# A change to a kernel

A Trainium2 kernel in Tile. Each change is traced through the code before it is run; then its result is given, and at the end why.

## The inputs

From the reference program:

~~~python
D_MODEL = 1024
BATCH = 1
SEQ = 256
DEPTH = 2
CTX_LEN = 256
GRID_W = 64
MLA_HEADS = 8
QK_NOPE_DIM = 64
QK_ROPE_DIM = 32
QK_HEAD_DIM = QK_NOPE_DIM + QK_ROPE_DIM
V_HEAD_DIM = 64
Q_LORA_RANK = 256
KV_LORA_RANK = 128
MLA_OUT = MLA_HEADS * V_HEAD_DIM
CONV_DIM = 512
CONV_K = 3
IN_SPLITS = [Q_LORA_RANK,
             Q_LORA_RANK + KV_LORA_RANK,
             Q_LORA_RANK + KV_LORA_RANK + QK_ROPE_DIM,
             Q_LORA_RANK + KV_LORA_RANK + QK_ROPE_DIM + CONV_DIM,
             Q_LORA_RANK + KV_LORA_RANK + QK_ROPE_DIM + 2 * CONV_DIM]
D_IN = Q_LORA_RANK + KV_LORA_RANK + QK_ROPE_DIM + 3 * CONV_DIM
KV_COL_START = Q_LORA_RANK
KV_COL_END = Q_LORA_RANK + KV_LORA_RANK + QK_ROPE_DIM
MIX_WIDTH = MLA_OUT + CONV_DIM
D_FF = 2816
N_MOD = 9
ROPE_BASE = 10000.0
EPS = 1e-6
Q_BLOCK = 128
ATTN_SCALE = 1.0 / math.sqrt(QK_HEAD_DIM)
kernel_name = "hybrid_mla_shortconv_macaron_dit"
_drawn_inputs = setup_inputs
def setup_inputs(seed: int = 0) -> dict:
    key = jax.random.key(seed)
    ks = jax.random.split(key, 20)
    f32 = jnp.float32
    def dense(k, shape, fan_in, gain=1.0):
        return jax.random.normal(k, shape, f32) * (gain * fan_in ** -0.5)
    def gains(k, shape):
        return 1.0 + 0.05 * jax.random.normal(k, shape, f32)
    return {
        "x": jax.random.normal(ks[0], (BATCH, SEQ, D_MODEL), f32),
        "c": jax.random.normal(ks[1], (BATCH, D_MODEL), f32),
        "ctx": jax.random.normal(ks[2], (BATCH, CTX_LEN, D_MODEL), f32),
        "c_ctx": jax.random.normal(ks[3], (D_MODEL,), f32),
        "w_ada": dense(ks[4], (DEPTH, D_MODEL, N_MOD * D_MODEL), D_MODEL, 0.5),
        "b_ada": 0.01 * jax.random.normal(ks[5], (DEPTH, N_MOD * D_MODEL), f32),
        "norm_w": gains(ks[6], (DEPTH, 3, D_MODEL)),
        "w_ffn1_in": dense(ks[7], (DEPTH, D_MODEL, 2 * D_FF), D_MODEL),
        "w_ffn1_out": dense(ks[8], (DEPTH, D_FF, D_MODEL), D_FF),
        "w_ffn2_in": dense(ks[9], (DEPTH, D_MODEL, 2 * D_FF), D_MODEL),
        "w_ffn2_out": dense(ks[10], (DEPTH, D_FF, D_MODEL), D_FF),
        "w_in": dense(ks[11], (DEPTH, D_MODEL, D_IN), D_MODEL),
        "q_norm_w": gains(ks[12], (DEPTH, Q_LORA_RANK)),
        "kv_norm_w": gains(ks[13], (DEPTH, KV_LORA_RANK)),
        "w_uq": dense(ks[14], (DEPTH, Q_LORA_RANK, MLA_HEADS * QK_HEAD_DIM), Q_LORA_RANK),
        "w_ukv": dense(ks[15], (DEPTH, KV_LORA_RANK, MLA_HEADS * (QK_NOPE_DIM + V_HEAD_DIM)), KV_LORA_RANK),
        "conv_w": dense(ks[16], (DEPTH, CONV_K, CONV_DIM), CONV_K),
        "w_out": dense(ks[17], (DEPTH, MIX_WIDTH, D_MODEL), MIX_WIDTH),
        "final_norm_w": gains(ks[18], (D_MODEL,)),
    }
def setup_inputs(seed=0):
    import zlib
    import numpy as np
    out = dict(_drawn_inputs(seed))
    spreads = {}
    factors = {'ctx': 3.66, 'b_ada': 3.235, 'q_norm_w': 8.0, 'kv_norm_w': 8.0}
    for name, (base, spread) in spreads.items():
        noise = np.random.default_rng([zlib.crc32(name.encode()), seed]).standard_normal(out[name].shape)
        drawn = base * np.exp(spread * noise) if base else spread * noise
        out[name] = __import__('jax').numpy.asarray(drawn.astype(out[name].dtype))
    for name, factor in factors.items():
        out[name] = (out[name] * factor).astype(out[name].dtype)
    return out
~~~

## The kernel

This version passes the check below.

~~~python
import math
from contextlib import ExitStack, nullcontext
import numpy as np
import concourse.bass as bass
import concourse.tile as tile
from concourse import mybir
from concourse._compat import with_exitstack
from concourse.masks import make_identity
F32 = mybir.dt.float32
F32R = mybir.dt.float32r
AF = mybir.ActivationFunctionType
ALU = mybir.AluOpType
AX = mybir.AxisListType
PSUM = bass.MemoryType.PSUM
P = 128
D = 1024
NKT = D // P
T = 256
TT = 2 * T
DEPTH = 2
HEADS = 8
NOPE = 64
ROPE = 32
QKD = NOPE + ROPE
VD = 64
QR = 256
KVR = 128
CONV = 512
DFF = 2816
NPAIR = DFF // P
HALF = NPAIR // 2
NMOD = 9
EPS = 1e-6
GRID_W = 64
ROPE_BASE = 10000.0
WCH = 1024
BUFS = {"h": 8, "a1": 4, "a2": 4, "a3": 4, "g": 3, "kq": 4, "wraw": 3, "whi": 5, "wlo": 5}
TBUFS = {"tmp": 2, "pr": 4, "cv": 2, "qf": 2}
HID = ("a1", "a2", "a3")
FILL = (0.9, 1.6)
AHEAD = (28, 32)
SKEW = 3
SKEW_IN = 1
NMM = 4
BURST = (5.0, 4.0)
KEYS_AT = (0, 1)
TAIL = 3
POOLED = 4
LAG = 2
NAHEAD = 2
EARLY = 6
LEAD = 1
EARLY_AT = (1, 1, 2, 2, 3, 3)
NT1 = 3
PACE = (1.75, 1.0, 1.4, 0.9)
@with_exitstack
def tile_kernel(ctx: ExitStack, tc: tile.TileContext, xT, ctxT, cT, cR, w_ada, b_ada, norm_w,
                f1i, f1o, f2i, f2o, f2r, w_in, qn_w, kvn_w, w_uq, w_ukv, conv_w, w_out, fin_w,
                qtab, out):
    nc = tc.nc
    def pool(name, bufs, **kw):
        return ctx.enter_context(tc.tile_pool(name=name, bufs=bufs, **kw))
    const = pool("const", 1)
    xp = pool("xp", 1)
    sp = pool("sp", 4)
    wp = pool("wp", 2)
    tp = pool("tp", 2)
    small = pool("small", 2)
    psm = pool("psm", NMM, space=PSUM)
    psn = pool("psn", 8 - NMM, space=PSUM)
    def slot(tag, name, shape=(P, WCH), dtype=F32):
        return sp.tile(list(shape), dtype, tag=tag, name=name, bufs=BUFS[tag])
    def pair(tag, name):
        t = slot(tag, name, (P, 2, TT), F32R)
        return t[:, 0, :], t[:, 1, :]
    def row(tag, name):
        return tp.tile([P, TT], F32, tag=tag, name=name, bufs=TBUFS[tag])
    def f32(ap):
        return ap.bitcast(F32)
    urgent = []
    def load(dst, src):
        with tc.issue_after(urgent[-1].ins) if urgent else nullcontext():
            return nc.sync.dma_start(dst, src)
    ident = const.tile([P, P], F32, name="ident")
    make_identity(nc, ident)
    mean_col = {}
    for n in (D, QR, KVR):
        mean_col[n] = const.tile([P, 1], F32, name=f"mean{n}")
        nc.vector.memset(mean_col[n], 1.0 / n)
    mhalf = const.tile([P, 4], F32, name="mhalf")
    nc.vector.memset(mhalf, -0.5)
    sel = const.tile([P, 2], F32, name="sel")
    nc.vector.tensor_copy(sel, ident[:, 0:2])
    for j in range(1, 4):
        nc.vector.tensor_tensor(sel, sel, ident[:, 32 * j:32 * j + 2], ALU.add)
    c_sb = const.tile([P, NKT, 2], F32, name="c_sb")
    nc.sync.dma_start(c_sb, cT)
    sc_pad = slot("g", "sc_pad")[:, 0:NKT * 32].rearrange("p (k c) -> p k c", c=32)
    nc.gpsimd.memset(sc_pad, 0.0)
    nc.scalar.activation(sc_pad[:, :, 0:2], c_sb, AF.Silu)
    scb = const.tile([P, 2, D], F32, name="scb")
    nw = const.tile([P, DEPTH, 3, NKT], F32, name="nw")
    ba = const.tile([P, DEPTH, NMOD, NKT], F32, name="ba")
    qnw = const.tile([P, DEPTH, 2], F32, name="qnw")
    kvnw = const.tile([P, DEPTH], F32, name="kvnw")
    cw = const.tile([P, DEPTH, 4, 3], F32, name="cw")
    qtb = const.tile([P, TT], F32, name="qtb")
    Xall = xp.tile([P, NKT, TT], F32, name="X")
    X = [Xall[:, m, :] for m in range(NKT)]
    first = [[const.tile([P, 2], F32, name=f"first{m}_{ct}") for ct in range(NKT)] for m in range(2)]
    def ada_first(ct):
        bank = psn.tile([P, TT], F32, tag="psn", name="psa")
        ps = bank[:, 0:T].rearrange("p (m c) -> p m c", c=P)
        for m in range(2):
            wt = slot(HID[m], "waf")
            waf = load(wt, w_ada[0, m, ct])
            for kt in (0, 2, 4, 6, 1, 3, 5, 7):
                j = kt // 2
                nc.tensor.matmul(ps[32 * j:32 * j + 32, m, :], sc_pad[:, kt, :], wt[:, kt * P:(kt + 1) * P],
                                 start=(kt % 2 == 0), stop=(kt % 2 == 1), tile_position=(0, 32 * j))
        st = row("cv", "ast")[:, 0:T].rearrange("p (m c) -> p m c", c=P)
        nc.scalar.copy(st, ps)
        return waf, st, bank[:, T:T + 4].rearrange("p (m c) -> p m c", c=2)
    def ada_first_end(ct, st, pt):
        for m in range(2):
            nc.tensor.matmul(pt[:, m, :], st[:, m, :], sel, start=True, stop=True)
        nc.vector.tensor_scalar_add(first[0][ct], pt[:, 0, :], ba[:, 0, 0, ct:ct + 1])
        md = first[1][ct]
        nc.vector.tensor_scalar(md, pt[:, 1, :], ba[:, 0, 1, ct:ct + 1], 1.0, ALU.add, ALU.add)
        nc.vector.tensor_scalar_mul(md, md, nw[:, 0, 0, ct:ct + 1])
    mods = [[None if (d, m) < (0, 2) else const.tile([P, 2, NKT], F32, name=f"mod{d}_{m}")
             for m in range(NMOD)] for d in range(DEPTH)]
    def needed(d, m):
        return [1] if d == DEPTH - 1 and m >= 5 else [0, 1]
    def ada_chunk(d, m, ct):
        wt = slot("g", "wa")
        load(wt, w_ada[d, m, ct])
        md = mods[d][m]
        for s in needed(d, m):
            junk = slot("g", "junk")
            nc.vector.scalar_tensor_tensor(junk, wt, 1.0, scb[:, s, :], ALU.mult, ALU.mult,
                                           accum_out=md[:, s, ct:ct + 1])
        if ct == NKT - 1:
            for s in needed(d, m):
                nc.vector.tensor_tensor(md[:, s, :], md[:, s, :], ba[:, d, m, :], ALU.add)
                if m % 3 == 1:
                    nc.vector.scalar_tensor_tensor(md[:, s, :], md[:, s, :], 1.0, nw[:, d, m // 3, :],
                                                   ALU.add, ALU.mult)
                if m in (2, 8):
                    nc.vector.tensor_scalar_mul(md[:, s, :], md[:, s, :], 0.5)
    def mod(d, m, s, kt):
        return first[m][kt][:, s:s + 1] if (d, m) < (0, 2) else mods[d][m][:, s, kt:kt + 1]
    ada_queue = [(d, m, ct) for d in range(DEPTH) for m in range(NMOD) for ct in range(NKT) if (d, m) >= (0, 2)]
    ada_due = [0.0]
    def ada(n, after):
        ada_due[0] += n
        while ada_due[0] >= 1:
            ada_due[0] -= 1
            if ada_queue:
                with tc.issue_after(after.ins):
                    ada_chunk(*ada_queue.pop(0))
    def ada_until(d, m):
        while ada_queue and ada_queue[0][:2] <= (d, m):
            ada_chunk(*ada_queue.pop(0))
    turn, pooled = [0], [False]
    def wload(src, n, tags=("whi", "wlo"), by=None):
        raw = slot("wraw", "wraw")[:, :n]
        load(raw, src)
        if by is not None:
            nc.vector.tensor_tensor(raw, raw, by, ALU.mult)
        w = [slot(t, "w" + p, dtype=F32R)[:, :n] for t, p in zip(tags, ("hi", "lo"))]
        turn[0] += 1
        if not (pooled[0] and turn[0] % POOLED == 0):
            split(*w, raw)
            return w
        nc.scalar.copy(w[0], raw)
        for a in range(0, n, TT):
            c = slice(a, a + TT)
            nc.gpsimd.tensor_tensor(w[1][:, c], raw[:, c], f32(w[0][:, c]), ALU.subtract)
        return w
    last_mm = [None]
    def mm3(ps, w, x, start, stop):
        nc.tensor.matmul(ps, w[0], x[0], start=start, stop=False)
        nc.tensor.matmul(ps, w[0], x[1], start=False, stop=False)
        last_mm[0] = nc.tensor.matmul(ps, w[1], x[0], start=False, stop=stop)
        return last_mm[0]
    def split(hi, lo, src, eng=nc.vector):
        nc.scalar.copy(hi, src)
        return eng.tensor_tensor(lo, src, f32(hi), ALU.subtract)
    def rstd(sqs, n_mean, ncols, name):
        nt = ncols // P
        ss = psn.tile([P, 4], F32, tag="psn", name="psn_s")
        for t in range(nt):
            for i, sq in enumerate(sqs):
                nc.tensor.matmul(ss[:, t:t + 1], sq[:, t * P:(t + 1) * P], mean_col[n_mean],
                                 start=(i == 0), stop=(i == len(sqs) - 1))
        v = small.tile([P, 4], F32, tag="v", name="v")
        nc.vector.tensor_scalar_add(v[:, :nt], ss[:, :nt], EPS)
        r = small.tile([P, 4], F32, tag="r", name="r")
        nc.gpsimd.tensor_tensor(r[:, :nt], v[:, :nt], mhalf[:, :nt], ALU.pow)
        R = psn.tile([P, TT], F32, tag="psn", name="psn_r")
        for t in range(nt):
            nc.tensor.matmul(R[:, t * P:(t + 1) * P], r[:, t:t + 1].broadcast_to([P, P]), ident, start=True, stop=True)
        return R[:, :ncols]
    class Norm:
        def __init__(self, d, i, streams):
            self.d, self.i, self.streams = d, i, streams
            self.acc = {s: small.tile([P, T], F32, tag=f"acc{s}", name=f"acc{s}", bufs=1) for s in streams}
            self.sums = {s: [self.acc[s]] for s in streams}
            self.H = None
            self.AX = []
        def ahead(self, m, s):
            hi, lo = pair(("a3", "kq")[m % 2], "ax")
            split(hi[:, 0:4], lo[:, 0:4], mod(self.d, 3 * self.i, s, m).broadcast_to([P, 4]))
            a, x = mod(self.d, 3 * self.i + 1, s, m), X[m][:, s * T:(s + 1) * T]
            nc.scalar.activation(hi[:, 4:4 + T], x, AF.Copy, scale=a)
            nc.vector.scalar_tensor_tensor(lo[:, 4:4 + T], x, a, f32(hi[:, 4:4 + T]), ALU.mult, ALU.subtract)
            self.AX.append((hi, lo))
        def add(self, m, s):
            xs = X[m][:, s * T:(s + 1) * T]
            if m == 0:
                nc.scalar.activation(self.acc[s], xs, AF.Square)
                return
            sq = small.tile([P, T], F32, tag="sq", name="sq")
            nc.scalar.activation(sq, xs, AF.Square)
            if m == NKT - 1 and len(self.streams) == 1:
                self.sums[s].append(sq)
            else:
                nc.vector.tensor_tensor(self.acc[s], self.acc[s], sq, ALU.add)
        def finish(self, s):
            R = rstd(self.sums[s], D, T, "n")
            if self.AX:
                self.R = row("qf", "R")[:, :T]
                nc.scalar.copy(self.R, R)
            for kt in range(NKT):
                self.apply(s, R, kt)
        def apply(self, s, R, kt):
            d, i, cs = self.d, self.i, slice(s * T, (s + 1) * T)
            x = X[kt][:, cs]
            if self.H is None:
                self.H = [pair("h", "h") for _ in range(NKT)]
            hi, lo = (h[:, cs] for h in self.H[kt])
            t1 = small.tile([P, T], F32, tag="t1", name="t1", bufs=NT1)
            nc.vector.scalar_tensor_tensor(t1, x, mod(d, 3 * i + 1, s, kt), R, ALU.mult, ALU.mult)
            nc.scalar.activation(hi, t1, AF.Identity, bias=mod(d, 3 * i, s, kt))
            nc.vector.scalar_tensor_tensor(lo, t1, mod(d, 3 * i, s, kt), f32(hi), ALU.add, ALU.subtract)
    def spans(streams, apart):
        if apart:
            return [(s * T, (s + 1) * T) for s in streams]
        return [(streams[0] * T, (streams[-1] + 1) * T)]
    def product(ps, w, xs, c, first=True, last=True):
        for k, x in enumerate(xs):
            mm3(ps, [v[:, k * P:(k + 1) * P] for v in w], [v[:, c[0]:c[1]] for v in x],
                first and k == 0, last and k == len(xs) - 1)
    def mmtile(c):
        return psm.tile([P, TT], F32, tag="mm", name="mm")[:, :c[1] - c[0]]
    def into_x(d, gate, streams, src, xs, nxt, pace=0):
        n = len(xs)
        held = {}
        if nxt is not None and nxt.d < DEPTH and len(streams) == 1:
            ada_until(nxt.d, 3 * nxt.i + 1)
        def block(b):
            i = b // NKT
            if i not in held:
                held[i] = wload(src(i), WCH)
            return [v[:, b % NKT * P:(b % NKT + 1) * P] for v in held[i]]
        for ms in (range(0, NKT - SKEW), range(NKT - SKEW, NKT)):
            apart = nxt is not None and ms.stop == NKT
            if apart and nxt.d < DEPTH:
                ada_until(nxt.d, 3 * nxt.i + 1)
            for c in spans(streams, apart):
                for m in ms:
                    pt = mmtile(c)
                    for k in range(n):
                        mm3(pt, block(m * n + k), [v[:, c[0]:c[1]] for v in xs[k]], k == 0, k == n - 1)
                    for s in streams:
                        if c[0] <= s * T < c[1]:
                            xm = X[m][:, s * T:(s + 1) * T]
                            end = nc.vector.scalar_tensor_tensor(xm, pt[:, s * T - c[0]:(s + 1) * T - c[0]],
                                                                 mod(d, gate, s, m), xm, ALU.mult, ALU.add)
                            if nxt is not None:
                                nxt.add(m, s)
                                if nxt.d < DEPTH and len(streams) == 1:
                                    nxt.ahead(m, s)
                    if not apart:
                        ada(0.7 * pace, end)
                if apart:
                    nxt.finish(c[0] // T)
    def gated(d, wi, j, nrm, streams):
        H = nrm.H
        done = [early.pop(0) for _ in range(2)] if early else None
        if not done:
            w = [wload(wi[d, j, gu], WCH) for gu in range(2)]
        hid = pair(HID[j % HALF % 3], "hid")
        if nrm.AX and j < NAHEAD:
            ps = [psn.tile([P, TT], F32, tag="psn", name="psf") if j == 0 else mmtile((0, TT)) for _ in range(2)]
            wb = small.tile([P, 2], F32, tag="wb", name="wb")
            f = []
            for gu in range(2):
                product(ps[gu][:, 0:T + 4], w[gu], nrm.AX, (0, T + 4))
                nc.scalar.copy(wb[:, gu:gu + 1], ps[gu][:, 0:1])
                f.append(row("pr", "f")[:, 0:T])
                nc.vector.tensor_tensor(f[gu], ps[gu][:, 4:4 + T], nrm.R, ALU.mult)
            nc.scalar.activation(f[0], f[0], AF.Silu, bias=wb[:, 0:1])
            nc.vector.scalar_tensor_tensor(f[1], f[1], wb[:, 1:2], f[0], ALU.add, ALU.mult)
            return hid, split(*[x[:, T:TT] for x in hid], f[1])
        for c in spans(streams, j < SKEW_IN and not done):
            ps = done or [mmtile(c) for _ in range(2)]
            if not done:
                for gu in range(2):
                    product(ps[gu], w[gu], H, c)
            sg = row("pr", "sg")[:, :c[1] - c[0]]
            nc.scalar.activation(sg, ps[0], AF.Silu)
            nc.vector.tensor_tensor(sg, sg, ps[1], ALU.mult)
            end = split(*[x[:, c[0]:c[1]] for x in hid], sg)
        return hid, end
    def ffn(d, wi, wo, gate, nrm, streams, nxt, pace):
        for half in range(2):
            hid = []
            for jj in range(HALF):
                x, end = gated(d, wi, half * HALF + jj, nrm, streams)
                hid.append(x)
                ada(pace, end)
            ada_until(d, gate)
            into_x(d, gate, streams, lambda i: wo[d, half, i], hid, nxt if half else None, pace)
    def ffn_end(d, wi, wr, gate, nrm):
        ada_until(d, gate)
        parts = [(tt, h) for tt in range(2) for h in range(2)]
        gb = slot("g", "gb")
        fwb = slot("g", "fwb")
        load(fwb, fin_w.broadcast_to([P, D]))
        xt, acc = {}, {}
        def spread(h, after):
            ps = mmtile((0, TT))
            for k in range(4):
                with tc.issue_after(after.ins):
                    nc.tensor.matmul(ps[:, k * P:(k + 1) * P], mod(d, gate, 1, 4 * h + k).broadcast_to([P, P]), ident,
                                     start=True, stop=True)
            nc.scalar.copy(gb[:, h * TT:(h + 1) * TT], ps)
        def turn_x(part, tag, after):
            tt, h = part
            ps = mmtile((0, TT))
            for k in range(4):
                with tc.issue_after(after.ins):
                    nc.tensor.transpose(ps[:, k * P:(k + 1) * P], X[4 * h + k][:, T + tt * P:T + (tt + 1) * P], ident)
            xt[part] = row(tag, "xt")
            nc.scalar.copy(xt[part], ps)
        def gather(part, k, x, w):
            tt, h = part
            ps = acc[part]
            cs, fs = slice(T + tt * P, T + (tt + 1) * P), slice(h * TT, (h + 1) * TT)
            end = mm3(ps, [v[:, cs] for v in x], [v[:, fs] for v in w], k == 0, k == NPAIR - 1)
            if k == 0 and part == parts[-1]:
                for i in range(4):
                    nc.tensor.matmul(ps[:, i * P:(i + 1) * P], X[4 * h + i][:, cs], ident, start=False, stop=False)
            return end
        hid, w = {}, {}
        for j in range(NPAIR):
            hid[j], end = gated(d, wi, j, nrm, [1])
            if j == 1:
                for h in range(2):
                    spread(h, last_mm[0])
            if j == 2:
                for part in parts:
                    acc[part] = psn.tile([P, TT], F32, tag="psn", name="pse")
            if 6 <= j < 9:
                turn_x(parts[j - 6], ("cv", "cv", "qf")[j - 6], last_mm[0])
            k = j - LAG
            if 0 <= j - 1:
                w[j - 1] = wload(wr[j - 1], WCH, by=gb)
            if 0 <= k < NPAIR - TAIL:
                for part in parts:
                    gather(part, k, hid[k], w[k])
        w[NPAIR - 1] = wload(wr[NPAIR - 1], WCH, by=gb)
        ms = small.tile([P, 4], F32, tag="ms", name="ms", bufs=1)
        z = {}
        for i, part in enumerate(parts):
            tt, h = part
            if i == 0:
                for p in parts[:2]:
                    for k in range(NPAIR - TAIL, NPAIR - 1):
                        gather(p, k, hid[k], w[k])
            with tc.issue_after(end.ins) if tt else nullcontext():
                for k in range(NPAIR - 1 if tt == 0 else NPAIR - TAIL, NPAIR):
                    end = gather(part, k, hid[k], w[k])
            x = acc[part]
            if part in xt:
                x = xt[part]
                nc.vector.tensor_tensor(x, acc[part], x, ALU.add)
            nc.scalar.activation(row("pr", "sqz"), x, AF.Square, scale=1.0 / math.sqrt(D), accum_out=ms[:, i:i + 1])
            z[h] = row("pr", "z") if part not in xt else x
            nc.vector.tensor_tensor(z[h], x, fwb[:, h * TT:(h + 1) * TT], ALU.mult)
            if h == 0:
                nc.vector.tensor_scalar_add(ms[:, i:i + 1], ms[:, i:i + 1], EPS)
                continue
            v = small.tile([P, 4], F32, tag="v", name="v")
            nc.vector.tensor_tensor(v[:, 0:1], ms[:, i:i + 1], ms[:, i - 1:i], ALU.add)
            r = small.tile([P, 4], F32, tag="r", name="r")
            nc.gpsimd.tensor_tensor(r[:, 0:1], v[:, 0:1], mhalf[:, 0:1], ALU.pow)
            nc.scalar.activation(z[0], z[0], AF.Copy, scale=r[:, 0:1])
            nc.vector.tensor_scalar_mul(z[1], z[1], r[:, 0:1])
            for hh, eng in ((0, nc.scalar), (1, nc.sync)):
                eng.dma_start(out[tt * P:(tt + 1) * P, hh * TT:(hh + 1) * TT], z[hh])
    def mixer(d, H, last, nxt):
        pooled[0] = True
        qs = [1] if last else [0, 1]
        q0 = qs[0] * T
        nq = len(qs) * T
        def proj(t):
            w = wload(w_in[d, t], WCH)
            pt = mmtile((q0, TT))
            product(pt, w, H, (q0, TT))
            return pt
        ckv = row("tmp", "ckv")
        sq = row("pr", "sqk")
        K = [pair("kq", "k") for _ in range(2)]
        w = [wload(w_in[d, t], WCH) for t in range(2)]
        for c in spans([0, 1], True):
            cs = slice(*c)
            ps = mmtile(c)
            product(ps, w[0], H, c)
            nc.scalar.copy(ckv[:, cs], ps)
            nc.scalar.activation(sq[:, cs], ckv[:, cs], AF.Square)
            ps = mmtile(c)
            product(ps, w[1], H, c)
            k1 = small.tile([P, T], F32, tag="t1", name="k1", bufs=NT1)
            k2 = small.tile([P, T], F32, tag="t1", name="k2", bufs=NT1)
            nc.vector.scalar_tensor_tensor(k1[64:96], ps[96:128], math.sqrt(QKD), qtb[96:128, cs], ALU.mult, ALU.mult)
            nc.vector.scalar_tensor_tensor(k2[64:96], ps[64:96], math.sqrt(QKD), qtb[64:96, cs], ALU.mult, ALU.mult)
            nc.vector.tensor_tensor(k2[64:96], k2[64:96], k1[64:96], ALU.add)
            split(K[0][0][64:96, cs], K[0][1][64:96, cs], k2[64:96])
        for k, r in ((K[0], 96), (K[1], 64), (K[1], 96)):
            for part, src in zip(k, K[0]):
                nc.sync.dma_start(f32(part[r:r + ROPE]), f32(src[64:96]))
        R = rstd([sq], KVR, TT, "kv")
        nc.vector.scalar_tensor_tensor(ckv, ckv, kvnw[:, d:d + 1], R, ALU.mult, ALU.mult)
        ckvn = pair("g", "ckvn")
        split(*ckvn, ckv)
        cq, sqq = [], []
        for i in range(2):
            ps = proj(2 + i)
            c = row("qf", "cq")[:, :nq]
            nc.scalar.copy(c, ps)
            cq.append(c)
            sq = row("pr", "sqq")[:, :nq]
            nc.scalar.activation(sq, c, AF.Square)
            sqq.append(sq)
        R = rstd(sqq, QR, nq, "q")
        cqn = []
        for i in range(2):
            nc.vector.scalar_tensor_tensor(cq[i], cq[i], qnw[:, d, i:i + 1], R, ALU.mult, ALU.mult)
            c = [x[:, :nq] for x in pair("g", "cqn")]
            split(*c, cq[i])
            cqn.append(c)
        MIX = [None] * 8
        def proj_steps(t):
            w = wload(w_in[d, t], WCH)
            pt = mmtile((q0, TT))
            for k in range(NKT):
                after = yield
                with tc.issue_after(after.ins) if after else nullcontext():
                    mm3(pt, [v[:, k * P:(k + 1) * P] for v in w], [v[:, q0:] for v in H[k]], k == 0, k == NKT - 1)
            return pt
        def conv(c):
            pg = yield from proj_steps(4 + 3 * c)
            g = row("cv", "g")[:, :nq]
            nc.scalar.copy(g, pg)
            px = yield from proj_steps(5 + 3 * c)
            nc.vector.tensor_tensor(g, g, px, ALU.mult)
            u = g.rearrange("p (s t) -> p s t", t=T)
            y = row("cv", "y")[:, :nq]
            yv = y.rearrange("p (s t) -> p s t", t=T)
            nc.scalar.activation(y, g, AF.Copy, scale=cw[:, d, c, 1:2])
            nc.vector.scalar_tensor_tensor(yv[:, :, 1:T], u[:, :, 0:T - 1], cw[:, d, c, 0:1], yv[:, :, 1:T],
                                           ALU.mult, ALU.add)
            nc.vector.scalar_tensor_tensor(yv[:, :, 0:T - 1], u[:, :, 1:T], cw[:, d, c, 2:3], yv[:, :, 0:T - 1],
                                           ALU.mult, ALU.add)
            pb = yield from proj_steps(6 + 3 * c)
            nc.vector.tensor_tensor(y, y, pb, ALU.mult)
            MIX[4 + c] = pair("a2", "mixc")
            split(*[x[:, q0:] for x in MIX[4 + c]], y)
        def convs():
            for c in range(4):
                yield from conv(c)
        steps = convs()
        for _ in range(1 + AHEAD[last]):
            next(steps)
        wv = wload(w_ukv[d, :, 512:1024], 512)
        vs = [slot(tag, "v", (P, 2, TT)) for tag in ("whi", "wlo")]
        V = [vs[tt // 2][:, tt % 2, :] for tt in range(4)]
        for tt in range(4):
            ps = psn.tile([P, TT], F32, tag="psn", name="psv")
            mm3(ps, [c[:, tt * P:(tt + 1) * P] for c in ckvn], wv, True, True)
            nc.scalar.copy(V[tt], ps)
        raw = slot("wraw", "wkraw")[:, 0:512]
        load(raw, w_ukv[d, :, 0:512])
        wk = pair("wraw", "wk")
        split(*wk, raw)
        def keys(t):
            ps = psn.tile([P, TT], F32, tag="psn", name="psk")
            mm3(ps, [w[:, t * P:(t + 1) * P] for w in wk], ckvn, True, True)
            return ps
        def keys_to(e, ps):
            split(K[e][0][0:NOPE], K[e][1][0:NOPE], ps[e * NOPE:(e + 1) * NOPE, :])
        def queries(h):
            raw = wp.tile([P, T], F32, tag="qraw", name="qraw")
            load(raw, w_uq[d, h])
            w = [wp.tile([P, T], F32R, tag=f"q{x}", name=f"wq{x}") for x in ("hi", "lo")]
            split(*w, raw)
            ps = psn.tile([P, TT], F32, tag="psn", name="psq")[:, :nq]
            for i in range(2):
                mm3(ps, [x[:, i * P:(i + 1) * P] for x in w], cqn[i], i == 0, i == 1)
            qf = row("qf", "qf")[:, :nq]
            nc.vector.tensor_tensor(qf, ps, qtb[:, q0:], ALU.mult)
            q = [x[:, :nq] for x in pair("kq", "q")]
            split(*q, qf)
            return q
        due = [BURST[last]]
        def filler(after):
            due[0] += FILL[last]
            while due[0] >= 1:
                due[0] -= 1
                try:
                    steps.send(after)
                except StopIteration:
                    due[0] = -1e9
        def scores(h, s, q):
            nk = TT if s else T
            probs = []
            for qt in range(2):
                qc = s * T - q0 + qt * P
                ps = psn.tile([P, TT], F32, tag="psn", name="pss")[:, :nk]
                filler(mm3(ps, [x[:, qc:qc + P] for x in q], [x[:, :nk] for x in K[h % 2]], True, True))
                nm = small.tile([P, 2], F32, tag="nm", name="nm", bufs=6)
                nc.vector.tensor_reduce(nm[:, 0:1], ps, op=ALU.max, axis=AX.X, negate=True)
                pr = row("pr", "pr")[:, :nk]
                nc.scalar.activation(pr, ps, AF.Exp, bias=nm[:, 0:1], accum_out=nm[:, 1:2])
                rc = small.tile([P, 1], F32, tag="rc", name="rc", bufs=6)
                nc.vector.reciprocal(rc, nm[:, 1:2])
                nc.vector.tensor_scalar_mul(pr, pr, rc)
                probs.append(pr)
            return probs
        def turned(s, probs):
            nk = TT if s else T
            pT = slot("a3", "pT", (P, 4, T))[:, :nk // P, :]
            for qt, pr in enumerate(probs):
                pt = psn.tile([P, TT], F32, tag="psn", name="pst")[:, :nk]
                for kt in range(nk // P):
                    end = nc.tensor.transpose(pt[:, kt * P:(kt + 1) * P], pr[:, kt * P:(kt + 1) * P], ident)
                filler(end)
                to = pT[:, :, qt * P:(qt + 1) * P]
                nc.scalar.copy(to, pt.rearrange("p (k t) -> p k t", t=P))
            return pT
        def attend(h, s, pT):
            t = h // 2
            nkt = 4 if s else 2
            ps = psn.tile([P, TT], F32, tag="psn", name="pso")[:, :T]
            for kt in range(nkt):
                r0 = kt % 2 * VD
                end = nc.tensor.matmul(ps[r0:r0 + VD, :], V[kt][:, h * VD:(h + 1) * VD], pT[:, kt, :],
                                       start=kt < 2, stop=kt >= nkt - 2, tile_position=(0, r0))
            filler(end)
            r = slice(h % 2 * VD, (h % 2 + 1) * VD)
            o = small.tile([P, T], F32, tag="t1", name="o1", bufs=NT1)[r]
            nc.scalar.copy(o, ps[VD:P])
            f = small.tile([P, T], F32, tag="sq", name="o2")[r]
            nc.vector.tensor_tensor(f, ps[0:VD], o, ALU.add)
            cs = slice(s * T, (s + 1) * T)
            if MIX[t] is None:
                MIX[t] = pair("a1", "mixa")
            split(MIX[t][0][r, cs], MIX[t][1][r, cs], f, nc.gpsimd)
        units = [(h, s) for h in range(HEADS) for s in qs]
        st1, st2 = {}, {}
        q = {0: queries(0)}
        for i in range(len(units) + 2):
            if i < len(units):
                h, s = units[i]
                if i == 0:
                    ps = keys(0)
                    keys_to(0, ps)
                    keys_to(1, ps)
                if s == KEYS_AT[last] and h % 2 and h + 1 < HEADS:
                    ps = keys(h // 2 + 1)
                    keys_to(0, ps)
                if s == qs[-1] and h + 1 < HEADS:
                    q[h + 1] = queries(h + 1)
                st1[i] = scores(h, s, q[h])
                if s == qs[-1] and h % 2 and h + 1 < HEADS:
                    keys_to(1, ps)
            if i >= 1 and i - 1 < len(units):
                st2[i - 1] = turned(units[i - 1][1], st1.pop(i - 1))
            if i >= 2:
                attend(*units[i - 2], st2.pop(i - 2))
        for _ in steps:
            pass
        pooled[0] = False
        ada_until(d, 5)
        order = (4, 5, 6, 7, 0, 1, 2, 3)
        into_x(d, 5, qs, lambda i: w_out[d, i], [MIX[k] for k in order], nxt)
    ends = {}
    for ct in range(LEAD):
        waf, *ends[ct] = ada_first(ct)
    nc.sync.dma_start(nw, norm_w)
    nc.sync.dma_start(ba, b_ada)
    for s, src in ((0, ctxT), (1, xT)):
        for a in (0, 4):
            nc.sync.dma_start(Xall[:, a:a + 4, s * T:(s + 1) * T],
                              src[a * P:(a + 4) * P, :].rearrange("(k p) t -> p k t", p=P))
    sums = [row("pr", "sums") for _ in range(2)]
    for s in range(2):
        for i in range(2):
            sq = slot("kq", "sq0", (P, 4, T))
            nc.scalar.activation(sq, Xall[:, 4 * i:4 * i + 4, s * T:(s + 1) * T], AF.Square)
            nc.vector.reduce_sum(sums[i][:, s * T:(s + 1) * T], sq.rearrange("p m t -> p t m"), axis=AX.X)
    R0 = row("tmp", "R0")
    nc.scalar.copy(R0, rstd(sums, D, TT, "n"))
    nrm = Norm(0, 0, [0, 1])
    early, at, we = [], [], []
    for ct in range(NKT + 1):
        while len(we) < EARLY and ct >= EARLY_AT[len(we)]:
            e = len(we)
            we.append(wload(f1i[0, e // 2, e % 2], WCH, ("whi", "wlo") if e < 4 else ("kq", "kq")))
        if ct < NKT and ct not in ends:
            waf, *ends[ct] = ada_first(ct)
        if ct >= 1:
            kt = ct - 1
            ada_first_end(kt, *ends[kt])
            for s in range(2):
                nrm.apply(s, R0[:, s * T:(s + 1) * T], kt)
            for e, w in enumerate(we):
                if e == len(early):
                    early.append((psm if e < 4 else psn).tile([P, TT], F32, tag="mm" if e < 4 else "psn", name="mme"))
                    at.append(0)
                for k in range(at[e], ct):
                    mm3(early[e], [v[:, k * P:(k + 1) * P] for v in w], nrm.H[k], k == 0, k == NKT - 1)
                at[e] = ct
    urgent.append(waf)
    for t, src in ((qnw, qn_w), (kvnw, kvn_w), (cw, conv_w), (qtb, qtab)):
        load(t, src)
    for s in range(2):
        load(scb[:, s, :], cR[s:s + 1, :].broadcast_to([P, D]))
    nc.scalar.activation(scb, scb, AF.Silu)
    for d in range(DEPTH):
        last = d == DEPTH - 1
        prev, nrm = nrm, Norm(d, 1, [0, 1])
        ffn(d, f1i, f1o, 2, prev, [0, 1], nrm, PACE[2 * d])
        qs = [1] if last else [0, 1]
        H, nrm = nrm.H, Norm(d, 2, qs)
        mixer(d, H, last, nrm)
        prev, nrm = nrm, None if last else Norm(d + 1, 0, qs)
        if last:
            ffn_end(d, f2i, f2r, 8, prev)
        else:
            ffn(d, f2i, f2o, 8, prev, qs, nrm, PACE[2 * d + 1])
def _tables():
    f = np.float32
    t = np.arange(T)
    inv = f(ROPE_BASE) ** (-np.arange(0, ROPE // 2, 2, dtype=f) / f(ROPE // 2))
    ar = (t // GRID_W).astype(f)[:, None] * inv
    ac = (t % GRID_W).astype(f)[:, None] * inv
    cos = np.concatenate([np.cos(ar), np.cos(ar), np.cos(ac), np.cos(ac)], 1).T
    sin = np.concatenate([-np.sin(ar), np.sin(ar), -np.sin(ac), np.sin(ac)], 1).T
    one, none = np.ones((ROPE, T), f), np.zeros((ROPE, T), f)
    cos, sin = np.concatenate([one, cos], 1), np.concatenate([none, sin], 1)
    q = np.concatenate([np.ones((NOPE, TT), f), cos, sin]) * f(1.0 / math.sqrt(QKD))
    return q.astype(f)
def _layout(i):
    i = {k: np.asarray(v) for k, v in i.items()}
    a = {}
    a["xT"] = i["x"][0].T
    a["ctxT"] = i["ctx"][0].T
    a["cT"] = np.stack([i["c_ctx"], i["c"][0]], -1).reshape(NKT, P, 2).transpose(1, 0, 2)
    a["cR"] = np.stack([i["c_ctx"], i["c"][0]])
    w = i["w_ada"].reshape(DEPTH, D, NMOD, NKT, P).transpose(0, 2, 3, 4, 1)
    f = w[0, 0:2].reshape(2, NKT, P, NKT, P).transpose(0, 1, 4, 3, 2).reshape(2, NKT, P, D)
    a["w_ada"] = np.concatenate([np.concatenate([f, w[0, 2:]])[None], w[1:]])
    a["b_ada"] = i["b_ada"].reshape(DEPTH, NMOD, NKT, P).transpose(3, 0, 1, 2)
    a["norm_w"] = i["norm_w"].reshape(DEPTH, 3, NKT, P).transpose(3, 0, 1, 2)
    for n in ("1", "2"):
        a[f"f{n}i"] = i[f"w_ffn{n}_in"].reshape(DEPTH, NKT, P, 2, NPAIR, P).transpose(0, 4, 3, 2, 1, 5).reshape(
            DEPTH, NPAIR, 2, P, D)
        m = DEPTH if n == "1" else DEPTH - 1
        o = i[f"w_ffn{n}_out"][:m].reshape(m, 2, HALF, P, NKT, P).transpose(0, 1, 4, 2, 3, 5)
        a[f"f{n}o"] = o.reshape(m, 2, HALF, NKT, P, P).transpose(0, 1, 2, 4, 3, 5).reshape(m, 2, HALF, P, D)
    a["f2r"] = i["w_ffn2_out"][DEPTH - 1].reshape(NPAIR, P, D)
    w = i["w_in"]
    q, kv = QR, QR + KVR
    pe, b = kv + ROPE, kv + ROPE
    swap = np.concatenate([np.arange(8, 16), np.arange(8), np.arange(24, 32), np.arange(16, 24)])
    wpe = w[:, :, kv:pe]
    tiles = [w[:, :, q:kv],
             np.concatenate([np.zeros((DEPTH, D, 64), w.dtype), wpe, wpe[:, :, swap]], -1),
             w[:, :, 0:P], w[:, :, P:QR]]
    for c in range(4):
        for o in (CONV, 2 * CONV, 0):
            tiles.append(w[:, :, b + o + c * P:b + o + (c + 1) * P])
    a["w_in"] = np.stack([t.reshape(DEPTH, NKT, P, P).transpose(0, 2, 1, 3).reshape(DEPTH, P, D) for t in tiles], 1)
    a["qn_w"] = i["q_norm_w"].reshape(DEPTH, 2, P).transpose(2, 0, 1)
    a["kvn_w"] = i["kv_norm_w"].T
    u = i["w_uq"].reshape(DEPTH, QR, HEADS, QKD)
    u = np.concatenate([u, u[..., NOPE:][..., swap]], -1)
    a["w_uq"] = u.reshape(DEPTH, 2, P, HEADS, P).transpose(0, 3, 2, 1, 4).reshape(DEPTH, HEADS, P, 2 * P)
    k = i["w_ukv"].reshape(DEPTH, P, HEADS, 2, 64)
    a["w_ukv"] = k.transpose(0, 1, 3, 2, 4).reshape(DEPTH, P, 1024)
    a["conv_w"] = i["conv_w"].reshape(DEPTH, 3, 4, P).transpose(3, 0, 2, 1)
    o = i["w_out"].reshape(DEPTH, 2, 4, P, NKT, P)[:, ::-1]
    a["w_out"] = o.transpose(0, 4, 3, 1, 2, 5).reshape(DEPTH, NKT, P, D)
    a["fin_w"] = i["final_norm_w"].reshape(1, D)
    a["qtab"] = _tables()
    return {k: np.ascontiguousarray(v) for k, v in a.items()}
def kernel(**inputs):
    import concourse.bacc as _bacc
    import concourse.tile as _tile
    from concourse.bass_utils import run_bass_kernel_spmd as _run
    nc = _bacc.Bacc("TRN2", target_bir_lowering=False, num_devices=1, dynamic_dma_scratch_size=1024)
    arrays, args = {}, {}
    for name, a in _layout(inputs).items():
        arrays[f"in_{name}"] = a
        args[name] = nc.dram_tensor(f"in_{name}", a.shape, mybir.dt.from_np(a.dtype), kind="ExternalInput").ap()
    o = nc.dram_tensor("out_0", (T, D), F32, kind="ExternalOutput").ap()
    with _tile.TileContext(nc, schedule_with_timeline_sim=True) as tc:
        tile_kernel(tc, out=o, **args)
    r = _run(nc, [arrays], core_ids=[0])
    return np.ascontiguousarray(r.results[0]["out_0"]).reshape(1, T, D)
~~~

## The check

Each version is built for the chip and then run in the instruction-level simulator with its race detector on. The run must end, and the outputs must be finite and agree with the reference within bounds. A version can fail by a data race, a semaphore race, a deadlock, NaN or inf, wrong values, a read of memory that it has not written, or a refusal by the build. The simulator fills memory that was never written with NaN and refuses most reads of bytes that still belong to an earlier tile. Tile gives a tile its slot at its first write; tiles of one tag take their slots in the order in which the code first writes them, while other ready work may be reordered; a deadlock over slots is found when the kernel is built. The race detector takes semaphore waits and drains, with what follows from them, as order. Queue order serves between TensorE's matmuls and transposes, except in the row-tile case below; on another engine it does not order a compute instruction's write after an earlier compute instruction's read, whatever the distance. It also counts as data races, when nothing orders them, two engines on one PSUM bank and 32-partition quadrant, reads included; two matmuls from different row tiles of one tiling mode into one bank and quadrant; and two Pool instructions in which different Q7 cores both read or both write the same 16 partitions, the cores being counted from each operand's start partition. A wait on an engine's compute instruction covers its earlier compute instructions. Most reads of SBUF or PSUM bytes last written under another tensor's name are refused, padding included.

## Change 1, to the kernel above

~~~diff
--- before.py
+++ after.py
@@ -34,7 +34,7 @@
 GRID_W = 64
 ROPE_BASE = 10000.0
 WCH = 1024
-BUFS = {"h": 8, "a1": 4, "a2": 4, "a3": 4, "g": 3, "kq": 4, "wraw": 3, "whi": 5, "wlo": 5}
+BUFS = {"h": 1, "a1": 4, "a2": 4, "a3": 4, "g": 3, "kq": 4, "wraw": 3, "whi": 5, "wlo": 5}
 TBUFS = {"tmp": 2, "pr": 4, "cv": 2, "qf": 2}
 HID = ("a1", "a2", "a3")
 FILL = (0.9, 1.6)
@@ -52,7 +52,9 @@
 LEAD = 1
 EARLY_AT = (1, 1, 2, 2, 3, 3)
 NT1 = 3
-PACE = (1.75, 1.0, 1.4, 0.9)
+PACE = ((0.9, 2.15), (0.8, 1.7), (0.9, 1.75))
+MIX_PACE = 0
+FAST = ((8, 10, 13, 15, 17, 19), (6, 8, 10, 13, 15, 17, 19), (6, 8, 10, 13, 15, 17, 19))
 @with_exitstack
 def tile_kernel(ctx: ExitStack, tc: tile.TileContext, xT, ctxT, cT, cR, w_ada, b_ada, norm_w,
                 f1i, f1o, f2i, f2o, f2r, w_in, qn_w, kvn_w, w_uq, w_ukv, conv_w, w_out, fin_w,
@@ -238,7 +240,8 @@
             d, i, cs = self.d, self.i, slice(s * T, (s + 1) * T)
             x = X[kt][:, cs]
             if self.H is None:
-                self.H = [pair("h", "h") for _ in range(NKT)]
+                self.all = slot("h", "h", (P, NKT, 2, TT), F32R)
+                self.H = [(self.all[:, k, 0, :], self.all[:, k, 1, :]) for k in range(NKT)]
             hi, lo = (h[:, cs] for h in self.H[kt])
             t1 = small.tile([P, T], F32, tag="t1", name="t1", bufs=NT1)
             nc.vector.scalar_tensor_tensor(t1, x, mod(d, 3 * i + 1, s, kt), R, ALU.mult, ALU.mult)
@@ -254,7 +257,7 @@
                 first and k == 0, last and k == len(xs) - 1)
     def mmtile(c):
         return psm.tile([P, TT], F32, tag="mm", name="mm")[:, :c[1] - c[0]]
-    def into_x(d, gate, streams, src, xs, nxt, pace=0):
+    def into_x(d, gate, streams, src, xs, nxt, pace=(0, 0)):
         n = len(xs)
         held = {}
         if nxt is not None and nxt.d < DEPTH and len(streams) == 1:
@@ -283,7 +286,7 @@
                                 if nxt.d < DEPTH and len(streams) == 1:
                                     nxt.ahead(m, s)
                     if not apart:
-                        ada(0.7 * pace, end)
+                        ada(pace[1], end)
                 if apart:
                     nxt.finish(c[0] // T)
     def gated(d, wi, j, nrm, streams):
@@ -314,13 +317,111 @@
             nc.vector.tensor_tensor(sg, sg, ps[1], ALU.mult)
             end = split(*[x[:, c[0]:c[1]] for x in hid], sg)
         return hid, end
-    def ffn(d, wi, wo, gate, nrm, streams, nxt, pace):
+    def moving_sums(H):
+        out = [[] for _ in range(4)]
+        tags = iter(("kq", "kq", "kq", "kq", "cv", "qf", "tmp", "q"))
+        def put(i, x):
+            tag = next(tags)
+            if tag == "q":
+                for k in range(2):
+                    t = [wp.tile([P, T], F32R, tag=f"q{n}", name="ts") for n in ("hi", "lo")]
+                    split(*t, x[:, k * T:(k + 1) * T])
+                    out[i].append(tuple(t))
+                return
+            hi, lo = pair("kq", "ts") if tag == "kq" else [
+                tp.tile([P, TT], F32R, tag=tag, name="ts", bufs=TBUFS[tag]) for _ in range(2)]
+            split(hi, lo, x)
+            out[i] += [(hi[:, k * T:(k + 1) * T], lo[:, k * T:(k + 1) * T]) for k in range(2)]
+        def sub(to, a, b, op=ALU.subtract):
+            nc.vector.tensor_tensor(to.rearrange("p (k t) -> p k t", t=T), a, b, op)
+        for p in range(2):
+            def h(i, s, part):
+                return f32(H[:, 4 * i + 2 * p:4 * i + 2 * p + 2, part, s * T:(s + 1) * T])
+            def v(x):
+                return x.rearrange("p (k t) -> p k t", t=T)
+            x, y = row("pr", "tx"), row("pr", "ty")
+            sub(x, h(0, 1, 0), h(0, 0, 0))
+            sub(y, h(0, 1, 1), h(0, 0, 1))
+            sub(x, v(x), v(y), ALU.add)
+            put(0, x)
+            x2 = row("pr", "tx")
+            sub(x2, h(1, 1, 0), v(x))
+            sub(x2, v(x2), h(1, 1, 1), ALU.add)
+            put(1, x2)
+            x, y = row("pr", "tx"), row("pr", "ty")
+            sub(x, h(1, 1, 0), h(0, 1, 0))
+            sub(y, h(1, 1, 1), h(0, 1, 1))
+            sub(x, v(x), v(y), ALU.add)
+            put(2, x)
+            x = row("pr", "tx")
+            sub(x, h(1, 0, 0), v(x2))
+            sub(x, v(x), h(1, 0, 1), ALU.add)
+            put(3, x)
+        return out
+    def gated_fast(d, wi, j, H, sums):
+        g, u = (slot("wraw", "wraw") for _ in range(2))
+        load(g, wi[d, j, 0])
+        load(u, wi[d, j, 1])
+        a, b = slice(0, TT), slice(TT, WCH)
+        def parts(src):
+            n = src.shape[-1]
+            w = [slot(t, "w" + p, dtype=F32R)[:, :n] for t, p in (("whi", "hi"), ("wlo", "lo"))]
+            split(*w, src)
+            return w
+        wg = parts(g)
+        w22 = parts(u[:, b])
+        nc.vector.tensor_tensor(g[:, a], g[:, a], u[:, a], ALU.subtract)
+        nc.vector.tensor_tensor(u[:, a], u[:, a], u[:, b], ALU.add)
+        nc.vector.tensor_tensor(u[:, b], u[:, b], g[:, a], ALU.subtract)
+        s12 = parts(u)
+        nc.vector.tensor_tensor(g[:, b], g[:, b], u[:, b], ALU.subtract)
+        s34 = parts(g)
+        h = [[[(x[0][:, s * T:(s + 1) * T], x[1][:, s * T:(s + 1) * T]) for x in H[4 * i:4 * i + 4]] for s in range(2)]
+             for i in range(2)]
+        def times(ps, w, half, xs):
+            for k in range(4):
+                c = half * TT + k * P
+                mm3(ps, [v[:, c:c + P] for v in w], xs[k], k == 0, k == 3)
+        def both(x):
+            return x.rearrange("p (k t) -> p k t", t=T)
+        def twice(x):
+            return both(x).broadcast_to([P, 2, T])
+        l, r = slice(0, T), slice(T, TT)
+        p15, p26 = (mmtile((0, TT)) for _ in range(2))
+        p37, p4 = (psn.tile([P, TT], F32, tag="psn", name="psg") for _ in range(2))
+        p, e = (row("pr", n) for n in ("pg", "eg"))
+        f = slot("g", "fg", (P, 4, T))
+        hid = pair(HID[j % HALF % 3], "hid")
+        times(p15[:, l], wg, 0, h[0][0])
+        times(p26[:, l], wg, 1, h[1][0])
+        times(p15[:, r], s12, 0, sums[0])
+        nc.scalar.copy(p, p15)
+        times(p26[:, r], s12, 1, sums[1])
+        nc.vector.tensor_tensor(f[:, 0:2, :], both(p26), twice(p[:, l]), ALU.add)
+        nc.vector.tensor_tensor(e[:, l], f[:, 1, :], p[:, r], ALU.add)
+        times(p37[:, r], s34, 0, sums[2])
+        nc.vector.tensor_tensor(e[:, r], p37[:, r], f[:, 1, :], ALU.add)
+        times(p37[:, l], s34, 1, h[1][1])
+        nc.vector.tensor_tensor(f[:, 2:4, :], both(p37), twice(e[:, l]), ALU.add)
+        nc.scalar.activation(f[:, 0::2, :], f[:, 0::2, :], AF.Silu)
+        times(p4[:, l], w22, 0, sums[3])
+        nc.vector.tensor_tensor(f[:, 1, :], p4[:, l], e[:, r], ALU.add)
+        x = row("pr", "sg")
+        nc.vector.tensor_tensor(both(x), f[:, 0::2, :], f[:, 1::2, :], ALU.mult)
+        return hid, split(*hid, x)
+    def ffn(d, wi, wo, gate, nrm, streams, nxt, pace, fast):
         for half in range(2):
             hid = []
             for jj in range(HALF):
-                x, end = gated(d, wi, half * HALF + jj, nrm, streams)
+                j = half * HALF + jj
+                if j == fast[0] - 3:
+                    sums = moving_sums(nrm.all)
+                if j in fast:
+                    x, end = gated_fast(d, wi, j, nrm.H, sums)
+                else:
+                    x, end = gated(d, wi, j, nrm, streams)
                 hid.append(x)
-                ada(pace, end)
+                ada(pace[0], end)
             ada_until(d, gate)
             into_x(d, gate, streams, lambda i: wo[d, half, i], hid, nxt if half else None, pace)
     def ffn_end(d, wi, wr, gate, nrm):
@@ -596,7 +697,7 @@
         pooled[0] = False
         ada_until(d, 5)
         order = (4, 5, 6, 7, 0, 1, 2, 3)
-        into_x(d, 5, qs, lambda i: w_out[d, i], [MIX[k] for k in order], nxt)
+        into_x(d, 5, qs, lambda i: w_out[d, i], [MIX[k] for k in order], nxt, (0, 0 if last else MIX_PACE))
     ends = {}
     for ct in range(LEAD):
         waf, *ends[ct] = ada_first(ct)
@@ -643,7 +744,7 @@
     for d in range(DEPTH):
         last = d == DEPTH - 1
         prev, nrm = nrm, Norm(d, 1, [0, 1])
-        ffn(d, f1i, f1o, 2, prev, [0, 1], nrm, PACE[2 * d])
+        ffn(d, f1i, f1o, 2, prev, [0, 1], nrm, PACE[2 * d], FAST[2 * d])
         qs = [1] if last else [0, 1]
         H, nrm = nrm.H, Norm(d, 2, qs)
         mixer(d, H, last, nrm)
@@ -651,7 +752,7 @@
         if last:
             ffn_end(d, f2i, f2r, 8, prev)
         else:
-            ffn(d, f2i, f2o, 8, prev, qs, nrm, PACE[2 * d + 1])
+            ffn(d, f2i, f2o, 8, prev, qs, nrm, PACE[1], FAST[1])
 def _tables():
     f = np.float32
     t = np.arange(T)
~~~

### Trace

**Step 1. Hunks.**
1. `BUFS["h"]` goes 8 to 1.
2. `PACE` becomes three pairs; `MIX_PACE` and `FAST` are new.
3. `Norm.apply` makes one tile `(P, NKT, 2, TT)` F32R and takes eight (hi, lo) views.
4. `into_x` takes a pair as `pace` and calls `ada(pace[1], end)`.
5. New `moving_sums`: tags pr, kq, cv, qf, tmp, qhi/qlo.
6. New `gated_fast`: wraw, whi/wlo, two psm banks, two psn banks, pr, g, HID.
7. `ffn` calls both by `fast`.
8. The mixer passes `(0, 0)` in both layers; the ffn calls index `PACE` and `FAST`.

**Step 2. The h tag.** Before: 8 × 2 × 512 × 4 B = 32 KiB. After: 1 × 8 × 2 × 512 × 4 = 32 KiB. Other slot sizes stay: fg is 4 × 256 × 4 = 4 KiB like any g tile, and the F32R sums in cv, qf and tmp are 2 KiB. SBUF does not grow.

**Step 3. Can one h slot block?** A new H is first written inside `nxt.finish(c[0] // T)`, at the tail of `into_x`. In `ffn`, readers of the old H are `gated`, `gated_fast` and `moving_sums`, all at j ≤ 21, coded before the second `into_x`. In the mixer, the readers, the direct `product` calls on `H` and then `proj` and `proj_steps`, end at `for _ in steps: pass`, again before `into_x`. No reader of the old tile depends on the new one, so the release comes. At the start, the early matmuls read `nrm.H[k]` for k < ct while later k are written; the regions are disjoint and need only data dependencies. For `Norm(1,2,[1])` only columns 256:512 are written. `ffn_end` reads `spans([1], ...)` = (256, 512), or AX. No unwritten column is read.

**Step 4. Indices.** d=0 uses entry 0, then entry 1 for ffn2; d=1 uses entry 2, and its ffn2 is `ffn_end`. Length 3 suffices. `fast[0] - 3` is 5, 3 and 3, each before the first fast j, so `sums` is bound. Only ffns with streams [0, 1] take this path, so both halves of H exist.

**Step 5. Modulation pacing.** Could a slower pace leave a modulation unwritten? `ada_until(d, gate)` precedes each `into_x`, and `ada_until(nxt.d, 3 * nxt.i + 1)` precedes the next norm. The mixer keeps `ada_until(d, 5)`. Any remainder is emitted there, so pace changes timing only.

**Step 6. Algebra of `moving_sums`.** Let B11=h(0,0), B12=h(0,1), B21=h(1,0), B22=h(1,1), with the first index the K half and the second the stream. Put 0 is (B12hi−B11hi)+(B12lo−B11lo)=T1. Put 1 is B22hi−T1+B22lo=T2. Put 2 is B22−B12=T3. Put 3 is B21−T2. For p=0 the K tiles are 4i, 4i+1; for p=1 they are 4i+2, 4i+3. Each put appends two, so `sums[i]` has four in order. Eight puts consume exactly eight tags.

**Step 7. Slots held by the sums.** kq: four pairs of 4 KiB fill four slots until j=19. Does anyone else want kq in that window? The early weights 4 and 5 are finished in the start loop, `ahead` needs a single stream, and K and q belong to the mixer. cv and qf: two tiles each for two slots; rivals are `ast`, `conv`, `cq`, `R` with AX, and `turn_x`, all outside a two-stream ffn's window. tmp: R0 is done before j=5, and ckv comes later. qhi/qlo: k=0,1 take two slots each. Nothing queued in the window waits on these.

The pr tag has 4 slots. In one p pass the order is x, y, x2, x, y, x. The fifth and sixth can use the slots of the first two, whose last readers are the first x2 operation and, for y, the add before `put(0, x)`. x2, the third, remains live for the sixth. No cycle.

**Step 8. Weight combinations.** A11=g[a], A12=g[b], A21=u[a], A22=u[b]. `wg` and `w22` are split before mutation. Then g[a]=A11−A21=S3; u[a]=A21+A22=S1; u[b]=A22−S3=A21+A22−A11=S2; s12=(S1,S2); g[b]=A12−S2=S4; s34=(S3,S4). The in-place writes follow readers on VectorE and, all but that of u[a], on ScalarE; Tile records those WAR edges and waits. whi/wlo take four of five slots; the next product takes the fifth and then wg's, free after the two earliest products. wraw holds two of three.

**Step 9. Results.** p15=(A11·B11, S1·T1)=(P1,P5). p26=(A12·B21, S2·T2)=(P2,P6). f[0:2]=(P1+P2, P1+P6)=(C11,U2). e[l]=U2+P5. p37[r]=S3·T3=P7, e[r]=U2+P7. p37[l]=S4·B22=P3. f[2:4]=(U2+P5+P3, U2+P5+P7)=(C12,C22). p4[l]=A22·(B21−T2), so f[1]=U2+P7+A22(B21−T2). Expanded, Winograd's form subtracts A22(T2−B21), which is the same: C21. Silu works on f[0], f[2], the gate for both streams; the factors are f[1], f[3], the up rows for both. Signs and streams agree. `times` with half 1 uses columns 512 to 1023; w22 uses half 0 of its 512 columns.

**Step 10. PSUM flags and collisions.** Does a second group's start in p15 or p26 harm the first? The PSUM page of the Trainium skill says `first_mm` clears written bits, not data, over the bank. The left group has had its last matmul, so no partial sum is lost. p37 is subtler: VectorE reads the right half, then TensorE writes the left half of the same bank. The columns are disjoint, which is no defence against a collision. Tile's bank tracker serializes two engines on one bank within a tensor, so the write waits for the read. f[2:4] then reads both halves after the left group. Only p4[:, l] is read; its right half stays unwritten and unread.

**Step 11. Operand legality.** Each VectorE add has one PSUM input: p26 with p, p37 with f, p37 with e, p4 with e. All start at partition 0, so no quadrant mismatch arises. `twice` makes [P,1,256] into [P,2,256] by a zero step. Matmul operands are F32R, written by `split` or, for H, by `apply`; `moving_sums` reads H through `f32`, as `apply` does. Free steps such as `f[:, 0::2, :]` stay in one partition.

**Step 12. g, psm and psn.** fg takes one of three g slots; the `ada` chunks after it want wa and junk, which the other two serve, and fg's finish needs none of them. gb and fwb occur only in `ffn_end`. psm needs two of four, psn two of four; p15 and p26 free without the next product. PE order is followed by readers that depend only on earlier matmuls. hid at j=10 takes a2 as its fourth user, after 1, 4 and 7.

**Step 13. Precision.** T sums are rounded once or twice in fp32 and then split hi/lo; three-term products remain. Six or seven of 22 tiles gain some cancellation, a small multiple of fp32 rounding. Normed activations keep both streams at similar scale. The exact bounds are not printed.

**Step 14. Weighing.** No fault was met. The riskiest access is the left-half write of p37 after VectorE's read of its right half; it is closed by Tile's same-bank serialization. Residual doubt lies in the builder's acceptance of the middle-dimension broadcast and in the numerical bounds. The forecast is a pass.

Verdict before the run: it passes the check (chance of passing: 85 in 100).

### Result

The version passed the check.

## Why change 1 passed

A near version deadlocked:

~~~text
DeadlockException: Deadlock detected!
Tile qraw_4693 (needed by I-4694, InstDMACopy from kernel.py::85) is waiting for a slot of tag 'qraw' (without tag= or offset=, a tile's tag is its name) of pool 'wp' (bufs=2); all of that tag's slots are held by qraw_4401, qraw_4546.
Tile wqhi_4403 (needed by I-4405, InstTensorCopy from kernel.py::190) is waiting for a slot of tag 'qhi' of pool 'wp' (bufs=2); all of that tag's slots are held by wqhi_4192, wqhi_4267.
Tile ts_719 (needed by I-720, InstTensorCopy from kernel.py::190) is waiting for a slot of tag 'kq' of pool 'sp' (bufs=4); all of that tag's slots are held by ts_691, ts_697, ts_705, ts_711.
[cut]
~~~

From that version to this one (the hunks that bear on the fault; 5 others are left out):

~~~diff
--- before.py
+++ after.py
@@ -320,7 +320,13 @@
     def moving_sums(H):
         out = [[] for _ in range(4)]
-        tags = iter(("kq", "kq", "kq", "kq", "kq", "cv", "qf", "tmp"))
+        tags = iter(("kq", "kq", "kq", "kq", "cv", "qf", "tmp", "q"))
         def put(i, x):
             tag = next(tags)
+            if tag == "q":
+                for k in range(2):
+                    t = [wp.tile([P, T], F32R, tag=f"q{n}", name="ts") for n in ("hi", "lo")]
+                    split(*t, x[:, k * T:(k + 1) * T])
+                    out[i].append(tuple(t))
+                return
             hi, lo = pair("kq", "ts") if tag == "kq" else [
                 tp.tile([P, TT], F32R, tag=tag, name="ts", bufs=TBUFS[tag]) for _ in range(2)]
~~~

The tightest place is storage for the eight transformed inputs of `moving_sums`. Every `gated_fast` call reads all of `sums`, so each of these tiles stays live from its `put` to the last fast j, 19. The rule, from the code and the message, is that a tag gives no more live tiles than its `bufs`. `BUFS` gives "kq" four slots, and the passing iterator names it exactly four times: `("kq", "kq", "kq", "kq", "cv", "qf", "tmp", "q")`. The four puts of p=0 take those; p=1 takes two slots each of cv, qf and tmp, then two each of qhi and qlo. In the code the mixer, the other user of qhi and qlo, stands before or after these ffn loops, never inside one, and tiles of one tag take their slots in the order in which the code first writes them.

The near version named "kq" five times. Its fifth put, the first of p=1, supplies `sums[0]` with K tiles 2 and 3, which the first product on `sums[0]` already needs. The four earlier pairs cannot be released before the fast products read them, and those wait for the fifth. The message says this directly: `ts_719` waits for tag 'kq' with bufs=4, held by `ts_691`, `ts_697`, `ts_705`, `ts_711`. The `qraw` and `wqhi` lines belong to mixer code and are likely downstream of that stall. The build stopped, so no program existed.

On a chip. No chip run of this version is shown, and a pass in the simulator leaves that open.

The trace in hindsight. The forecast was right. Step 7 decided it: four long-lived pairs in four kq slots, the other four puts in tags with room, and no rival in the window.

Step 13 is false in "T sums are rounded once or twice in fp32". `put(0, x)` and `put(2, x)` follow three VectorE operations each. T2 adds two to T1's three, making five, and the last put adds two more, making seven.

The result settles both doubts of step 14: the builder accepted the `twice` broadcast, and the numerical bounds held on the checked inputs. Step 13 rested on bounds that are not printed. Step 11 is false in "Each VectorE add has one PSUM input": the add into `e[:, l]` reads `f[:, 1, :]` and `p[:, r]`, both in SBUF. At most one PSUM input holds for every add, so its conclusion stands.

To carry over. When a change keeps a set of precomputed tiles live across a loop, count the tiles per tag against that tag's `bufs`, and check that no consumer needs a tile beyond the count before the earlier ones can be released.
